# A change to a kernel

A Trainium2 kernel in Tile. Each change is traced through the code before it is run; then its result is given, and at the end why.

## The inputs

From the reference program:

~~~python
D_MODEL = 2048
BATCH = 1
SEQ = 256
DEPTH = 2
GRID_W = 64
HEAD_DIM = 128
NA_HEADS = 4
NA_WIN_ROWS = 8
NA_WIN_COLS = 16
MLA_HEADS = 6
MLA_Q_RANK = 512
MLA_KV_RANK = 256
MLA_NOPE = 128
MLA_ROPE = 64
MLA_V = 128
MLA_Q_BLOCK = 128
ROPE_THETA = 10000.0
SWA_HEADS = 6
SWA_KV_HEADS = 2
SWA_WINDOW = 128
SWA_BLOCK = 128
D_A = NA_HEADS * HEAD_DIM
D_B = MLA_HEADS * MLA_V
D_C = SWA_HEADS * HEAD_DIM
D_MIX = D_A + D_B + D_C
IN_A = 3 * D_A
IN_B = MLA_Q_RANK + MLA_KV_RANK + MLA_ROPE
IN_C = (SWA_HEADS + 2 * SWA_KV_HEADS) * HEAD_DIM
D_IN = IN_A + IN_B + IN_C
D_FF = -(-8 * D_MODEL // (3 * 256)) * 256
DEEPNORM_ALPHA = (2 * DEPTH) ** 0.25
DEEPNORM_BETA = (8 * DEPTH) ** -0.25
LN_EPS = 1e-5
RMS_EPS = 1e-6
NEG_INF = -1e30
kernel_name = "hybrid_parallel_heads_encoder"
_drawn_inputs = setup_inputs
def setup_inputs(seed: int = 0) -> dict:
    key = jax.random.key(seed)
    ks = jax.random.split(key, 20)
    L, D = DEPTH, D_MODEL
    nrm = jax.random.normal
    beta = DEEPNORM_BETA
    col_scale = np.ones((D_IN,), dtype=np.float32)
    col_scale[2 * D_A:3 * D_A] = beta
    v_c0 = IN_A + IN_B + (SWA_HEADS + SWA_KV_HEADS) * HEAD_DIM
    col_scale[v_c0:v_c0 + SWA_KV_HEADS * HEAD_DIM] = beta
    ukv_scale = np.ones((MLA_HEADS, MLA_NOPE + MLA_V), dtype=np.float32)
    ukv_scale[:, MLA_NOPE:] = beta
    ukv_scale = ukv_scale.reshape(-1)
    return {
        "x": nrm(ks[0], (BATCH, SEQ, D), jnp.float32),
        "c": nrm(ks[1], (BATCH, D), jnp.float32),
        "w_ada": nrm(ks[2], (L, D, 6 * D), jnp.float32) * (0.1 * D ** -0.5),
        "b_ada": nrm(ks[3], (L, 6 * D), jnp.float32) * 0.01,
        "w_in": nrm(ks[4], (L, D, D_IN), jnp.float32) * (D ** -0.5) * jnp.asarray(col_scale),
        "na_rpb": nrm(ks[5], (L, NA_HEADS, 2 * NA_WIN_ROWS - 1, 2 * NA_WIN_COLS - 1), jnp.float32) * 0.1,
        "mla_q_norm": 1.0 + 0.02 * nrm(ks[6], (L, MLA_Q_RANK), jnp.float32),
        "mla_kv_norm": 1.0 + 0.02 * nrm(ks[7], (L, MLA_KV_RANK), jnp.float32),
        "mla_w_uq": nrm(ks[8], (L, MLA_Q_RANK, MLA_HEADS * (MLA_NOPE + MLA_ROPE)), jnp.float32) * (MLA_Q_RANK ** -0.5),
        "mla_w_ukv": nrm(ks[9], (L, MLA_KV_RANK, MLA_HEADS * (MLA_NOPE + MLA_V)), jnp.float32) * (MLA_KV_RANK ** -0.5) * jnp.asarray(ukv_scale),
        "swa_sink": nrm(ks[10], (L, SWA_HEADS), jnp.float32) * 0.5,
        "out_norm_g": 1.0 + 0.02 * nrm(ks[11], (L, D_MIX), jnp.float32),
        "w_o": nrm(ks[12], (L, D_MIX, D), jnp.float32) * (D_MIX ** -0.5) * beta,
        "ln1_g": 1.0 + 0.02 * nrm(ks[13], (L, D), jnp.float32),
        "ln1_b": 0.02 * nrm(ks[14], (L, D), jnp.float32),
        "w_gu": nrm(ks[15], (L, D, 2 * D_FF), jnp.float32) * (D ** -0.5),
        "w_down": nrm(ks[16], (L, D_FF, D), jnp.float32) * (D_FF ** -0.5) * beta,
        "ln2_g": 1.0 + 0.02 * nrm(ks[17], (L, D), jnp.float32),
        "ln2_b": 0.02 * nrm(ks[18], (L, D), jnp.float32),
    }
def setup_inputs(seed=0):
    import zlib
    import numpy as np
    out = dict(_drawn_inputs(seed))
    spreads = {}
    factors = {'na_rpb': 3.061,
     'mla_q_norm': 8.0,
     'mla_kv_norm': 6.67,
     'swa_sink': 8.0,
     'out_norm_g': 5.299}
    for name, (base, spread) in spreads.items():
        noise = np.random.default_rng([zlib.crc32(name.encode()), seed]).standard_normal(out[name].shape)
        drawn = base * np.exp(spread * noise) if base else spread * noise
        out[name] = __import__('jax').numpy.asarray(drawn.astype(out[name].dtype))
    for name, factor in factors.items():
        out[name] = (out[name] * factor).astype(out[name].dtype)
    return out
~~~

## The kernel

This version passes the check below. Parts that the changes do not touch are left out, as marked.

~~~python
import math
from contextlib import ExitStack
import numpy as np
import concourse.bass as bass
import concourse.tile as tile
from concourse import mybir
from concourse._compat import with_exitstack
F32 = mybir.dt.float32
F32R = mybir.dt.float32r
AF = mybir.ActivationFunctionType
ALU = mybir.AluOpType
AX = mybir.AxisListType
PSUM = bass.MemoryType.PSUM
P = 128
D = 2048
S = 256
L = 2
KT = D // P
GRID_W = 64
WIN_COLS = 16
A_HEADS = 4
B_HEADS = 6
C_HEADS = 6
C_KV = 2
ROPE = 64
D_FF = 5632
NFF = D_FF // P
FFG = 4
GSZ = NFF // FFG
ALPHA = (2 * L) ** 0.25
LN_EPS = 1e-5
RMS_EPS = 1e-6
BIG = 1e30
SC_AC = 128 ** -0.5
SC_B = 192 ** -0.5
NVEC = 96 + 64 + 4 + 2 + 16
HK = KT // 2
HB, KO = 6, 12
KS, NS = 11, 12
HO, KC = 7, 10
RES = (0, 1, 2, 3, 4, 5, 6, 7, 20, 21, 16, 17, 18, 19)
ROT = (22, 14, 15, 8, 9, 10, 11, 12, 13)
HEAD1 = (20, 21, 16, 17, 18, 19)
def _stream0():
    seq = [(n, k) for k in range(HK) for n in RES]
    for j in range(HK):
        seq += [(ROT[j], k) for k in range(HK)]
        seq += [(n, HK + j) for n in RES]
    seq += [(ROT[HK], k) for k in range(HK)]
    return seq + [(n, k) for n in ROT for k in range(HK, KT)]
def _stream_gu0():
    seq = [(n, k) for k in range(KS) for n in range(HB)]
    for n in range(HB, NS):
        seq += [(n, k) for k in range(KS)]
    for n in range(NS):
        seq += [(n, k) for k in range(KS, KT)]
    return seq
def _stream_head():
    return [(n, k) for k in range(KO) for n in range(HB)] + [(n, k) for n in range(HB) for k in range(KO, KT)]
def _stream_o():
    return [(n, k) for n in range(HO) for k in range(KC)] + [(n, k) for k in range(KC, KT) for n in range(HO)]
def _pieces(t, seq):
    ns, ks = np.array(seq).T
    b = t.reshape(-1, P, KT, P)[ns, :, ks]
    return b.reshape(-1, KT, P, P).transpose(0, 2, 1, 3).reshape(-1, P, KT * P)
T2K, T1K, RAWB, HIB = 28, 31, 4, 4
DEFER = 8
RATE = ((0.19, 0.135, 0.135), (0.04, 0.05, 0.05))
NPOOL = 4
V_ADA, V_LN1G, V_LN1B, V_LN2G, V_LN2B = 0, 96, 112, 128, 144
V_QN, V_KVN, V_GN = 160, 164, 166
C_ID, C_FOLD, C_CS, C_MASK, C_ONES, C_DIST = 0, 128, 256, 512, 576, 704
NCONST = 1088
SLOPES = [float(np.float32(2.0 ** (-8.0 * (i + 1) / C_HEADS))) for i in range(C_HEADS)]
@with_exitstack
def tile_encoder(ctx: ExitStack, tc: tile.TileContext, xT, cB, w_ada, vecs, rpb, sink, consts,
                 w_in, w_va, w_vc, w_uq, w_ukv, w_o, w_gu, w_dn, out):
    nc = tc.nc
    pe, ve, ac, po, sy = nc.tensor, nc.vector, nc.scalar, nc.gpsimd, nc.sync
    cst = ctx.enter_context(tc.tile_pool(name="cst", bufs=1))
    wp = ctx.enter_context(tc.tile_pool(name="wp", bufs=1))
    sb = ctx.enter_context(tc.tile_pool(name="sb", bufs=1))
    ps = ctx.enter_context(tc.tile_pool(name="ps", bufs=1, space=PSUM))
    def t2k(name):
        return sb.tile([P, 512], F32, tag="t2k", bufs=T2K, name=name)
    def t2kr(name):
        return sb.tile([P, 512], F32R, tag="t2k", bufs=T2K, name=name)
    def t1k(name):
        return sb.tile([P, S], F32, tag="t1k", bufs=T1K, name=name)
    def tmp(name, tag="tmp", bufs=6):
        return sb.tile([P, S], F32, tag=tag, bufs=bufs, name=name)
    def small(name, n=2):
        return sb.tile([P, n], F32, tag="small", bufs=24, name=name)
    def pg(name):
        return ps.tile([P, 512], F32, tag="g", bufs=4, name=name)
    def pa(tag, bufs, name):
        return ps.tile([P, 512], F32, tag=tag, bufs=bufs, name=name)
    cs = cst.tile([P, NCONST], F32, name="cs")
    ident = cs[:, C_ID:C_ID + P]
# ... lines 100 to 102 left out
    ones = cs[:, C_ONES:C_ONES + P]
    dist = cs[:, C_DIST:C_DIST + 384]
    cond = cst.tile([P, D], F32, name="cond")
    crow = wp.tile([P, D], F32, tag="raw", bufs=RAWB, name="crow")
    sy.dma_start(out=crow[:1], in_=cB)
    vec = cst.tile([P, L * NVEC], F32, name="vec")
    sy.dma_start(out=vec, in_=vecs)
    snk = cst.tile([P, L * C_HEADS], F32, name="snk")
    nsnk = cst.tile([P, L * C_HEADS], F32, name="nsnk")
    def late_constants():
        sy.dma_start(out=cs, in_=consts)
        sy.dma_start(out=snk, in_=sink)
        ve.tensor_scalar(out=nsnk, in0=snk, scalar1=-1.0, scalar2=None, op0=ALU.mult)
    one = tmp("one")
# ... lines 117 to 120 left out
        ac.activation(out=cond[:, i:i + 512], in_=cb[:], func=AF.Silu)
    eps_ln = cst.tile([P, 1], F32, name="eps_ln")
    ve.memset(eps_ln, LN_EPS / (ALPHA * ALPHA))
    warm = cst.tile([P, 1], F32, name="warm")
    eps_rms = cst.tile([P, 1], F32, name="eps_rms")
    ve.memset(eps_rms, RMS_EPS)
    ax = cst.tile([P, KT, S], F32, name="ax")
    def vcol(l, c, n=1):
        return vec[:, l * NVEC + c:l * NVEC + c + n]
    mods = {}
    for l in range(L):
        for part in range(6):
            mods[l, part] = cst.tile([P, KT], F32, name=f"mod{l}_{part}")
    gate = [None]
    last_mm = [None]
# ... lines 136 to 140 left out
    def ada_group(l, part):
        return 1 if l == 0 and part == 1 else 4 if l == 0 else KT
    def ada_finish(l, part, c0, n):
        m = mods[l, part][:, c0:c0 + n]
        if part in (2, 5):
            ve.tensor_scalar(out=m, in0=m, scalar1=1.0, scalar2=1.0 / ALPHA, op0=ALU.add, op1=ALU.mult)
        elif part in (1, 4):
            ac.activation(out=m, in_=m, func=AF.Copy, bias=1.0)
    def ada(n):
        for _ in range(n):
# ... lines 151 to 153 left out
            w = wp.tile([P, D], F32, tag="raw", bufs=RAWB, name=f"ada{l}_{part}_{k}")
            sy.dma_start(out=w, in_=w_ada[l, part * KT + k])
            with after(gate[0]), tc.high_priority(100 if l == 0 and part < 2 else -1000):
                ve.tensor_tensor_reduce(out=w, in0=w, in1=cond, op0=ALU.mult, op1=ALU.add, scale=1.0,
                                        scalar=vcol(l, V_ADA + part * KT + k), accum_out=mods[l, part][:, k:k + 1])
            g = ada_group(l, part)
# ... lines 160 to 162 left out
    def need(l, part, k=KT - 1):
        g = ada_group(l, part)
        k += g - 1 - k % g
        while (l, part, k) in ada_pending:
            ada(1)
    def pace(us):
        credit[0] += credit[1] * us
        while credit[0] >= 1.0:
            credit[0] -= 1.0
            ada(1)
    uid = [0]
    def raw_ins(i):
        return i.ins if hasattr(i, "ins") else i
    def after(*ins):
        st = ExitStack()
        for i in ins:
            if i is not None:
                st.enter_context(tc.issue_after(i))
        return st
    def wload(src, cols, splits, gates=(), lo_eng=None):
        uid[0] += 1
        u = uid[0]
        pace(5.2 * cols / 2048)
        raw = wp.tile([P, 2048], F32, tag="raw", bufs=RAWB, name=f"raw{u}")
        sy.dma_start(out=raw[:, :cols], in_=src)
        res = []
        c0 = 0
        for i, n in enumerate(splits):
            hi = wp.tile([P, 1024], F32R, tag="hi", bufs=HIB, name=f"hi{u}_{i}")
            lo = wp.tile([P, 1024], F32R, tag="lo", bufs=HIB, name=f"lo{u}_{i}")
            eng = lo_eng[i] if lo_eng else ve
            with after(*gates):
                ac.activation(out=hi[:, :n], in_=raw[:, c0:c0 + n], func=AF.Copy)
                eng.tensor_tensor(out=lo[:, :n], in0=raw[:, c0:c0 + n], in1=hi[:, :n].bitcast(F32), op=ALU.subtract)
            res.append((c0, n, hi, lo))
            c0 += n
        def get(c, n):
            for s0, m, hi, lo in res:
                if s0 <= c and c + n <= s0 + m:
                    return hi[:, c - s0:c - s0 + n], lo[:, c - s0:c - s0 + n]
            raise AssertionError
        return get
    def gemm_t(acc, get, c0, X, kts):
        n = len(kts)
        for run in (range(n),):
            for i in run:
                pe.matmul(acc[:], lhsT=get(c0 + i * P, P)[0], rhs=X[kts[i]][:], start=(i == 0), stop=False)
            for i in run:
                last_mm[0] = raw_ins(pe.matmul(acc[:, :S], lhsT=get(c0 + i * P, P)[1], rhs=X[kts[i]][:, :S],
                                               start=False, stop=(i == n - 1)))
    def gemm_last(acc, get, X, kts):
        ops = []
        for i, k in enumerate(kts):
            h, lo = get(i * P, P)
            ops += [(h, X[k][:, :S]), (h, X[k][:, S:]), (lo, X[k][:, :S])]
        for i, (w, x) in enumerate(ops):
            m_ = pe.matmul(acc[:, :S], lhsT=w, rhs=x, start=(i == 0), stop=(i == len(ops) - 1))
        last_mm[0] = raw_ins(m_)
    def gemm_one(acc, get, c0, X, kts):
        for i, k in enumerate(kts):
            h, lo = get(c0 + i * P, P)
            mm_one(acc, h, lo, X[k], i == 0, i == len(kts) - 1)
    def mm_one(acc, h, lo, x, first, end, **kw):
        m_ = pe.matmul(acc[:, :S], lhsT=h, rhs=x[:, :S], start=first, stop=False, **kw)
        pe.matmul(acc[:, :S], lhsT=h, rhs=x[:, S:], start=False, stop=False, **kw)
        last_mm[0] = raw_ins(pe.matmul(acc[:, :S], lhsT=lo, rhs=x[:, :S], start=False, stop=end, **kw))
        return raw_ins(m_)
    def take(acc, dst, scale=1.0):
        ac.activation(out=dst, in_=acc[:, :S], func=AF.Copy, scale=scale)
    def take_add(acc, dst, scale=1.0):
        ve.scalar_tensor_tensor(out=dst, in0=acc[:, :S], scalar=scale, in1=dst, op0=ALU.mult, op1=ALU.add)
    def combine(acc, dst, scale=1.0):
        t = tmp(f"cmb{uid[0]}")
        if isinstance(scale, float):
            ac.activation(out=t, in_=acc[:, S:], func=AF.Copy, scale=scale)
        else:
            ac.activation(out=t, in_=acc[:, S:], func=AF.Identity, scale=scale)
        ve.scalar_tensor_tensor(out=dst, in0=acc[:, :S], scalar=scale, in1=t, op0=ALU.mult, op1=ALU.add)
    def combine_add(acc, dst, scale=1.0):
        t = tmp(f"cma{uid[0]}")
        ac.activation(out=t, in_=acc[:, S:], func=AF.Copy, scale=scale)
        po.tensor_tensor(out=dst, in0=dst, in1=t, op=ALU.add)
        ve.scalar_tensor_tensor(out=dst, in0=acc[:, :S], scalar=scale, in1=dst, op0=ALU.mult, op1=ALU.add)
    def split(u, dst):
        ac.activation(out=dst[:, :S], in_=u, func=AF.Copy)
        return ve.tensor_tensor(out=dst[:, S:], in0=u, in1=dst[:, :S].bitcast(F32), op=ALU.subtract)
    def token_stat(sums, n, cols, st):
        for j, s_ in enumerate(sums):
            for h in range(2):
                c = cols[j] + h
                last_mm[0] = raw_ins(pe.matmul(st[:, c:c + 1], lhsT=s_[:, h * P:(h + 1) * P], rhs=n, start=True,
                                               stop=True))
    inv = {}
    for nm in (512, 256, 768, 2048):
        inv[nm] = cst.tile([P, 1], F32, name=f"inv{nm}")
        ve.memset(inv[nm], 1.0 / nm)
    def rms_bcast(sumsq, n, name, between):
        st = pa("y", 1, f"st_{name}")
        token_stat([sumsq], inv[n], [0], st)
        r = small(f"r_{name}")
        ac.activation(out=r, in_=st[:, 0:2], func=AF.Sqrt, bias=eps_rms[:, 0:1], scale=1.0)
        ve.reciprocal(out=r, in_=r)
        dg = tmp(f"dg_{name}", "dg", 2)
        for h in range(2):
            ve.tensor_scalar(out=dg[:, h * P:(h + 1) * P], in0=ident, scalar1=r[:, h:h + 1], scalar2=None,
                             op0=ALU.mult)
        between()
        bc = pa("y", 1, f"bc_{name}")
        pe.matmul(bc[:, :S], lhsT=ones, rhs=dg[:], start=True, stop=True)
        return bc
    def acc_sq(acc_tile, src, first, name):
        if first:
            ac.activation(out=acc_tile, in_=src, func=AF.Square)
        else:
            t = tmp(name)
            ac.activation(out=t, in_=src, func=AF.Square)
            ve.tensor_tensor(out=acc_tile, in0=acc_tile, in1=t, op=ALU.add)
    def attend_start(name, score, bias, nsink, sinkcol):
        pace(3.0)
# ... lines 282 to 285 left out
        pp = sb.tile([P, 2, S], F32, tag="pp", bufs=2, name=f"pp_{name}")
        for t in range(2):
            st = sc[:, t * S:(t + 1) * S]
            if bias is None:
                ve.tensor_reduce(out=mn[:, t:t + 1], in_=st, axis=AX.X, op=ALU.min)
                src = st
            else:
                ve.tensor_tensor_reduce(out=pp[:, t], in0=st, in1=bias(t), op0=ALU.add, op1=ALU.min,
                                        scale=1.0, scalar=3.0e38, accum_out=mn[:, t:t + 1])
                src = pp[:, t]
            if nsink is not None:
                ve.tensor_tensor(out=mn[:, t:t + 1], in0=mn[:, t:t + 1], in1=nsink, op=ALU.min)
            ac.activation(out=pp[:, t], in_=src, func=AF.Exp, scale=-1.0, bias=mn[:, t:t + 1],
                          accum_out=rs[:, t:t + 1])
        if nsink is not None:
            es = small(f"es_{name}")
            ac.activation(out=es, in_=mn, func=AF.Exp, scale=1.0, bias=sinkcol)
            ve.tensor_tensor(out=rs, in0=rs, in1=es, op=ALU.add)
        ve.reciprocal(out=rs, in_=rs)
        for t in range(2):
            ve.tensor_scalar(out=pp[:, t], in0=pp[:, t], scalar1=rs[:, t:t + 1], scalar2=None, op0=ALU.mult)
        return pp
    def attend_end(name, pp, V, vcol0, yacc):
        ptp = pa("pt", 1, f"ptp_{name}")
        for b in range(2):
            for t in range(2):
                pe.transpose(out=ptp[:, b * S + t * P:b * S + (t + 1) * P], in_=pp[:, t, b * P:(b + 1) * P],
                             identity=ident)
        pt = sb.tile([P, 512], F32, tag="pts", bufs=2, name=f"pt_{name}")
        ac.activation(out=pt, in_=ptp, func=AF.Copy)
        for b in range(2):
            pe.matmul(yacc, lhsT=V[b][:, vcol0:vcol0 + P], rhs=pt[:, b * S:(b + 1) * S],
                      start=(b == 0), stop=(b == 1))
    def qk_score(q, k):
        def f(sc):
            for t in range(2):
                pe.matmul(sc[:, t * S:(t + 1) * S], lhsT=q[:, t * P:(t + 1) * P], rhs=k[:], start=True, stop=True)
        return f
    def first_x(k):
        ada(2)
        if k % 4 == 0:
            sy.dma_start(out=ax[:, k:k + 4], in_=xT[:, k:k + 4])
        u = tmp(f"u0_{k}")
        ac.activation(out=u, in_=ax[:, k], func=AF.Identity, scale=mods[0, 1][:, k:k + 1],
                      bias=mods[0, 0][:, k:k + 1])
        xk = t2kr(f"X0_{k}")
        split(u, xk)
        return xk
    def rms_scale_split(raws, bc, gcol, name):
        res = []
        for i, r in enumerate(raws):
            ve.scalar_tensor_tensor(out=r, in0=r, scalar=gcol(i), in1=bc[:, :S], op0=ALU.mult, op1=ALU.mult)
            y = t2kr(f"{name}_{i}")
            split(r, y)
            res.append(y)
        return res
    live = [None]
    def spin(name, n):
        d_ = pa("s", 2, f"spin{name}")
        with after(last_mm[0]):
            for _ in range(n):
                pe.matmul(d_[:], lhsT=live[0][:, :P], rhs=live[0][:], start=True, stop=True)
    def ln_and_next(l, which, s1, s2, last, q1, a1):
        gb = V_LN1G if which == 1 else V_LN2G
        st = pa("y", 1, f"lnst{l}_{which}")
        spin(f"a{l}_{which}", 6)
        token_stat([s1, s2], inv[2048], [0, 2], st)
        spin(f"b{l}_{which}", 6)
        m = sb.tile([P, 8], F32, tag="lnsm", bufs=2, name=f"lnm{l}_{which}")
        ac.activation(out=m[:, 4:6], in_=st[:, 0:2], func=AF.Square)
        ve.tensor_tensor(out=m[:, 4:6], in0=st[:, 2:4], in1=m[:, 4:6], op=ALU.subtract)
        ac.activation(out=m[:, 6:8], in_=m[:, 4:6], func=AF.Sqrt, bias=eps_ln[:, 0:1], scale=1.0)
        ve.reciprocal(out=m[:, 0:2], in_=m[:, 6:8])
        ve.scalar_tensor_tensor(out=m[:, 2:4], in0=st[:, 0:2], scalar=-1.0, in1=m[:, 0:2],
                                op0=ALU.mult, op1=ALU.mult)
        dg = sb.tile([P, 512], F32, tag="pts", bufs=2, name=f"lndg{l}_{which}")
        bcr = pa("pt", 1, f"lnbr{l}_{which}")
        bcn = pa("y", 1, f"lnbn{l}_{which}")
        for i in range(4):
            d_ = dg[:, i * P:(i + 1) * P]
            if i < 2:
                ve.tensor_scalar(out=d_, in0=ident, scalar1=m[:, i:i + 1], scalar2=None, op0=ALU.mult)
            else:
                ac.activation(out=d_, in_=ident, func=AF.Copy, scale=m[:, i:i + 1])
            if i % 2 == 1:
                last_mm[0] = raw_ins(pe.matmul((bcr if i == 1 else bcn)[:, :S], lhsT=ones,
                                               rhs=dg[:, (i - 1) * P:(i + 1) * P], start=True, stop=True))
        spin(f"c{l}_{which}", 7)
        gates = [(q1, a1), ()]
        if last:
            sbc = sb.tile([P, 512], F32, tag="pts", bufs=2, name="lnsbc")
            ac.activation(out=sbc[:, :S], in_=bcr[:, :S], func=AF.Copy)
            ac.activation(out=sbc[:, S:], in_=bcn[:, :S], func=AF.Copy)
            split_ = KT - NPOOL
            order = list(range(split_))
            for i in range(NPOOL):
                order.insert(3 * i + 2, split_ + i)
            done = set()
            for k in order:
                t = tmp(f"lt{l}_{which}_{k}")
                if k >= split_:
                    po.tensor_tensor(out=t, in0=ax[:, k], in1=sbc[:, :S], op=ALU.mult)
                    po.tensor_tensor(out=t, in0=t, in1=sbc[:, S:], op=ALU.add)
                else:
                    ve.tensor_tensor(out=t, in0=ax[:, k], in1=bcr[:, :S], op=ALU.mult)
                    ve.tensor_tensor(out=t, in0=t, in1=bcn[:, :S], op=ALU.add)
                ac.activation(out=ax[:, k], in_=t, func=AF.Identity, scale=vcol(l, gb + k), bias=vcol(l, gb + KT + k))
                done.add(k)
                j = k - k % 2
                if j in done and j + 1 in done:
                    sy.dma_start(out=out[:, j:j + 2], in_=ax[:, j:j + 2])
            return None, None, None
        sc_, sh_ = (mods[l, 4], mods[l, 3]) if which == 1 else (mods[l + 1, 1], mods[l + 1, 0])
        cf = cst.tile([P, 2, KT], F32, tag="cf", bufs=2, name=f"cf{l}_{which}")
        lg, lb = vcol(l, gb, KT), vcol(l, gb + KT, KT)
        def coef(k0, n):
            a_, b_ = cf[:, 0, k0:k0 + n], cf[:, 1, k0:k0 + n]
            ve.tensor_tensor(out=a_, in0=lg[:, k0:k0 + n], in1=sc_[:, k0:k0 + n], op=ALU.mult)
            ve.tensor_tensor(out=b_, in0=lb[:, k0:k0 + n], in1=sc_[:, k0:k0 + n], op=ALU.mult)
            ve.tensor_tensor(out=b_, in0=b_, in1=sh_[:, k0:k0 + n], op=ALU.add)
        by_k = l == 0 and which == 1
        if not by_k:
            coef(0, KT)
        Xn = {}
        actg = [None]
        def make(k):
            if by_k and k % 4 == 0:
                need(l, 4, k)
                need(l, 3, k)
                coef(k, 4)
            t = tmp(f"lt{l}_{which}_{k}")
            ve.tensor_tensor(out=t, in0=ax[:, k], in1=bcr[:, :S], op=ALU.mult)
            t, t_ = ax[:, k], t
            ve.tensor_tensor(out=t, in0=t_, in1=bcn[:, :S], op=ALU.add)
            u = tmp(f"lu{l}_{which}_{k}")
            xk = t2kr(f"X{l}_{which}_{k}")
            g_, b_ = cf[:, 0, k:k + 1], cf[:, 1, k:k + 1]
            if k < 2:
                a_ = raw_ins(ac.activation(out=xk[:, :S], in_=t, func=AF.Identity, scale=g_, bias=b_))
                if k == 0:
                    actg[0] = a_
                ve.tensor_scalar(out=u, in0=t, scalar1=g_, scalar2=b_, op0=ALU.mult, op1=ALU.add)
                i_ = ve.tensor_tensor(out=xk[:, S:], in0=u, in1=xk[:, :S].bitcast(F32), op=ALU.subtract)
            else:
                ac.activation(out=u, in_=t, func=AF.Identity, scale=g_, bias=b_)
                i_ = split(u, xk)
            later.append((k, l, gb))
            if k == 1:
                gates[1] = (raw_ins(i_), actg[0])
            if k == KT - 1:
                gate[0] = raw_ins(i_)
            Xn[k] = xk
            return xk
        return make, Xn, gates
    later = []
    def affine(n):
        for _ in range(min(n, len(later))):
            k, l_, gb = later.pop(0)
            ac.activation(out=ax[:, k], in_=ax[:, k], func=AF.Identity, scale=vcol(l_, gb + k),
                          bias=vcol(l_, gb + KT + k))
    def residual(l, acc, n, gate_, s1, s2, final, name, one=False):
        if final and (n == KT - 1 or one):
            ve.scalar_tensor_tensor(out=ax[:, n], in0=acc[:, :S], scalar=gate_, in1=ax[:, n], op0=ALU.mult, op1=ALU.add)
        else:
            t = tmp(f"rt_{name}")
            ac.activation(out=t, in_=acc[:, S:], func=AF.Identity, scale=gate_)
            po.tensor_tensor(out=ax[:, n], in0=ax[:, n], in1=t, op=ALU.add)
            ve.scalar_tensor_tensor(out=ax[:, n], in0=acc[:, :S], scalar=gate_, in1=ax[:, n], op0=ALU.mult, op1=ALU.add)
        if final:
            if n == 0:
                ac.activation(out=s1, in_=ax[:, n], func=AF.Copy)
                ac.activation(out=s2, in_=ax[:, n], func=AF.Square)
            else:
                q = tmp(f"rq_{name}")
                i1 = ac.activation(out=q, in_=ax[:, n], func=AF.Square)
                (ve if n == KT - 1 or one else po).tensor_tensor(out=s1, in0=s1, in1=ax[:, n], op=ALU.add)
                d1 = ve.tensor_tensor(out=s2, in0=s2, in1=q, op=ALU.add)
                return raw_ins(d1), raw_ins(i1)
        return None
    allk = list(range(KT))
    made, X, gates = first_x, {}, None
    class Stream:
        def __init__(self, seq, src, name, gates=None, one=False, x=None):
            self.seq, self.src, self.name, self.gates, self.x = seq, src, name, gates, x
            self.pos, self.at, self.cur, self.one = 0, -1, None, one
        def mm(self, acc, n, k, first, end, **kw):
            assert self.seq[self.pos] == (n, k)
            self.load()
            i = self.pos
            h, lo = self.cur((i % KT) * P, P)
            self.pos += 1
            x = (X if self.x is None else self.x)[k]
            if self.one:
                return mm_one(acc, h, lo, x, first, end, **kw)
            pe.matmul(acc[:], lhsT=h, rhs=x[:], start=first, stop=False)
            last_mm[0] = raw_ins(pe.matmul(acc[:, :S], lhsT=lo, rhs=x[:, :S], start=False, stop=end))
        def load(self):
            i = self.pos
            if i % KT == 0 and i != self.at:
                self.at = i
                g_ = self.gates[min(i // KT, 1)] if self.gates else ()
                self.cur = wload(self.src[i // KT], 2048, (1024, 1024), g_)
        def tile(self, n, k0, k1, acc=None):
            acc = pg(f"{self.name}_{n}_{k0}") if acc is None else acc
            for k in range(k0, k1):
                self.mm(acc, n, k, k == k0, k == k1 - 1)
            return acc
    def head_block(src, made, gates, name):
        accs = [pg(f"{name}_{i}") for i in range(4)] + [pa("s", 2, f"{name}_{i}") for i in range(4, HB)]
        st = Stream(_stream_head(), src, name, gates)
        for n, k in st.seq:
            st.load()
            if k not in X:
                X[k] = made(k)
            st.mm(accs[n], n, k, k == 0, k == KT - 1)
        return accs
    st_in = Stream(_stream0(), w_in[0], "in0", one=True)
    for l in range(L):
        def w_in_tile(n, dst, scale=1.0):
            if l == 0:
                take_add(st_in.tile(n, HK, KT), dst, scale)
                return
            get = wload(w_in[l, HB + n - sum(h < n for h in HEAD1)], 2048, (1024, 1024))
            affine(2)
            acc = pg(f"in{l}_{n}")
            gemm_t(acc, get, 0, X, allk)
            combine(acc, dst, scale)
        def product(acc, get, c0, X_, kts, dst, scale=1.0):
            gemm_one(acc, get, c0, X_, kts)
            take(acc, dst, scale)
        class VProj:
            def __init__(self, src, width, npieces, name):
                self.src, self.width, self.per, self.name, self.acc = src, width, KT // npieces, name, None
# ... lines 519 to 535 left out
            def done(self):
                for h in range(2):
                    v = t2k(f"V{self.name}{l}_{h}")
                    ac.activation(out=v[:, :self.width], in_=self.acc[h][:, :self.width], func=AF.Copy)
                    self.V[h] = v
            V = None
# ... lines 542 to 545 left out
        nba = sb.tile([P, A_HEADS, 384], F32, tag="nba", bufs=1, name=f"nba{l}")
# ... lines 547 to 565 left out
        def square(n):
            if n >= 20:
                acc_sq(sqk, ckv[n - 20], n == 20, f"sqkt{l}_{n}")
            elif n >= 16:
                acc_sq(sqq, cq[n - 16], n == 16, f"sqqt{l}_{n}")
        def x_of(k):
            X[k] = made(k)
            return X[k]
        if l == 0:
# ... lines 575 to 577 left out
            def rows(k):
                for i, n in enumerate(RES):
                    kw = dict(skip_group_check=True)
                    if k == 0 and i % 2:
                        with after(opened):
                            st_in.mm(res[n], n, k, False, False, **kw)
                        continue
                    opened = st_in.mm(res[n], n, k, k == 0, k == KT - 1, **kw)
            def first_half(j):
                n = ROT[j]
                half = rot[:, j % 2 * S:(j % 2 + 1) * S]
                take(st_in.tile(n, 0, HK, half), dst[n][0], dst[n][1])
# ... lines 590 to 603 left out
        else:
            sy.dma_start(out=nba, in_=rpb[l])
            X = {}
# ... lines 607 to 611 left out
        def w_in_(n):
            return lambda: w_in_tile(n, *dst[n])
# ... lines 614 to 618 left out
        Y = [None] * KT
# ... lines 620 to 637 left out
        def vcol_(c):
            return vcol(l, c)
        def head_a(h):
            return attend_start(f"a{l}_{h}", qk_score(qa[h], ka[h]),
                                lambda t: nba[:, h, (2 - 2 * t) * GRID_W:(6 - 2 * t) * GRID_W], None, None)
        def normed(ys, sq, n, gcol, name, tail):
            if tail[0]:
                tail[0]()
            bc = rms_bcast(sq, n, name, tail[1])
            res_ = rms_scale_split(ys, bc, gcol, "Y" + name)
            if tail[2]:
                tail[2]()
            return res_
        def rotary_key():
            w_in_tile(22, kr)
            ve.tensor_tensor(out=kr, in0=kr, in1=cossin, op=ALU.mult)
# ... lines 654 to 657 left out
        ac.activation(out=kpe, in_=kpp[:, :S], func=AF.Copy)
# ... lines 659 to 664 left out
        def k_b():
            get = wload(w_ukv[l, :, 0:1536], 1536, (768, 768))
            for h in range(B_HEADS):
                acc = pg(f"kn{l}_{h}")
                k_ = t1k(f"kn{l}_{h}")
                product(acc, get, h * 256, Xkv, [0, 1], k_)
                kn.append(k_)
        def v_b():
            vb = sb.tile([P, 2, 768], F32, tag="nba", bufs=1, name=f"vb{l}")
            Vb.extend(vb[:, h] for h in range(2))
            get = wload(w_ukv[l, :, 1536:3072], 1536, (768, 768))
            for h in range(2):
                for j in range(2):
                    acc = pg(f"vb{l}_{h}_{j}")
                    o = acc[:, :384]
                    for k in range(2):
                        hi, lo = get(k * 768 + j * 384, 384)
                        xh = Xkv[k][:, h * P:(h + 1) * P]
                        xl = Xkv[k][:, S + h * P:S + (h + 1) * P]
                        pe.matmul(o, lhsT=xh, rhs=hi, start=(k == 0), stop=False)
                        pe.matmul(o, lhsT=xh, rhs=lo, start=False, stop=False)
                        pe.matmul(o, lhsT=xl, rhs=hi, start=False, stop=(k == 1))
                    ac.activation(out=Vb[h][:, j * 384:(j + 1) * 384], in_=o, func=AF.Copy)
        qn, qp = {}, {}
        def q_pair(g):
            def f():
                get = wload(w_uq[l, g], 2048, (1024, 1024))
                for j in range(2):
                    h = 2 * g + j
                    acc = pg(f"qn{l}_{h}")
                    qn[h] = t1k(f"qn{l}_{h}")
                    product(acc, get, (2 * j) * 512, Xq, [0, 1, 2, 3], qn[h], -SC_B)
                    acc = pg(f"qp{l}_{h}")
                    qp[h] = t1k(f"qp{l}_{h}")
                    product(acc, get, (2 * j + 1) * 512, Xq, [0, 1, 2, 3], qp[h], -SC_B)
                    ve.tensor_tensor(out=qp[h], in0=qp[h], in1=cossin, op=ALU.mult)
            return f
        def head_b(h):
            def score(sc):
                for t in range(2):
                    o = sc[:, t * S:(t + 1) * S]
                    pe.matmul(o, lhsT=qn[h][:, t * P:(t + 1) * P], rhs=kn[h][:], start=True, stop=False)
                    pe.matmul(o, lhsT=qp[h][:, t * P:(t + 1) * P], rhs=kpe[:], start=False, stop=True)
            return attend_start(f"b{l}_{h}", score, None, None, None)
        def values_c():
            vc_.piece(1)()
            vc_.done()
# ... lines 712 to 714 left out
        weave("b", B_HEADS, head_b, Vb, lambda h: h * P, 4, [q_pair(1), q_pair(2)] + fc[4:8],
              (None, vc_.piece(0), values_c))
        so = Stream(_stream_o(), w_o[l], f"o{l}", one=l == 0, x=Y)
        oacc = {}
        def o_part(n, tag, bufs, k0=0, k1=KC):
            def f():
                if k0 == 0:
                    oacc[n] = pa(tag, bufs, f"oh{l}_{n}")
                for k in range(k0, k1):
                    so.mm(oacc[n], n, k, k == 0, False)
            return f
        def head_c(h):
            nb = sb.tile([P, 384], F32, tag="nbc", bufs=2, name=f"nbc{l}_{h}")
            po.tensor_scalar(out=nb, in0=dist, scalar1=SLOPES[h], scalar2=None, op0=ALU.mult)
            return attend_start(f"c{l}_{h}", qk_score(qc[h], kc[h // (C_HEADS // C_KV)]),
                                lambda t: nb[:, (1 - t) * P:(1 - t) * P + S],
                                nsnk[:, l * C_HEADS + h:l * C_HEADS + h + 1],
                                snk[:, l * C_HEADS + h:l * C_HEADS + h + 1])
        hk_ = KC // 2
        weave("c", C_HEADS, head_c, vc_.V, lambda h: h // (C_HEADS // C_KV) * P, 10,
              [o_part(0, "g", 4), o_part(1, "g", 4), o_part(2, "g", 4, 0, hk_), o_part(2, "g", 4, hk_, KC),
               o_part(3, "g", 4, 0, hk_), o_part(3, "g", 4, hk_, KC)],
              (o_part(4, "s", 2), o_part(5, "s", 2), o_part(6, "pt", 1)))
        affine(KT)
        s1, s2 = t1k(f"s1_{l}_1"), t1k(f"s2_{l}_1")
        for k in range(KC, KT):
            for n in range(HO):
                so.mm(oacc[n], n, k, False, k == KT - 1)
        for n in range(KT):
            need(l, 2, KT - 1 if l else n)
            if n == KT - 4:
                need(l, 3, KT - 1 if l else KT - 1 - DEFER // 2)
                credit[1] = 0.0
            if n < HO:
                acc = oacc[n]
            else:
                get = wload(w_o[l, n], 2048, (1024, 1024))
                acc = pg(f"o{l}_{n}")
                if n == KT - 1 or l == 0:
                    gemm_last(acc, get, Y, allk)
                else:
                    gemm_t(acc, get, 0, Y, allk)
            r_ = residual(l, acc, n, mods[l, 2][:, n:n + 1], s1, s2, True, f"o{l}_{n}", l == 0)
            if n == KT - 3:
                lastr = r_
        live[0] = Y[KT - 1]
        made, X, gates = ln_and_next(l, 1, s1, s2, False, *lastr)
        X = {}
        parts = {}
        if l == 0:
            accs = [pg(f"gu0_h{i}") for i in range(4)] + [pa("s", 2, f"gu0_h{i}") for i in range(4, HB)]
            st_gu = Stream(_stream_gu0(), w_gu[0], "gu0", gates, one=True)
            for k in range(KS):
                for n in range(HB):
                    st_gu.load()
                    if k not in X:
                        X[k] = made(k)
                    st_gu.mm(accs[n], n, k, k == 0, k == KS - 1)
            for n in range(NS):
                parts[n] = t1k(f"gup{n}")
                take(accs[n] if n < HB else st_gu.tile(n, 0, KS), parts[n])
                if n >= HB - 1:
                    k0, k1 = [KS + (KT - KS) * (n - HB + i) // (NS - HB) for i in (1, 2)]
                    for k in range(k0, min(k1, KT)):
                        X[k] = made(k)
        else:
            head = head_block(w_gu[l], made, gates, f"gu{l}_h")
        mix = {}
        for g in range(FFG):
            credit[1] = RATE[l][1 if g == 0 else 2]
            H = []
            for j in range(GSZ):
                f = g * GSZ + j
                hs = []
                for w in range(2):
                    if 2 * f + w in parts:
                        u = parts[2 * f + w]
                        take_add(st_gu.tile(2 * f + w, KS, KT), u)
                        hs.append(u)
                        continue
                    if 2 * f + w < HB and l:
                        acc = head[2 * f + w]
                    else:
                        get = wload(w_gu[l, 2 * f + w], 2048, (1024, 1024))
                        acc = pg(f"gu{l}_{f}_{w}")
                        gemm_t(acc, get, 0, X, allk)
                    u = t1k(f"gu{l}_{f}_{w}")
                    combine(acc, u)
                    hs.append(u)
                if 2 * f >= NS:
                    affine(2)
                ac.activation(out=hs[0], in_=hs[0], func=AF.Silu)
                ve.tensor_tensor(out=hs[1], in0=hs[0], in1=hs[1], op=ALU.mult)
                hk = t2kr(f"H{l}_{f}")
                split(hs[1], hk)
                H.append(hk)
                if g == FFG - 1:
                    for n in range(2 * j, min(2 * j + 2, KT)):
                        need(l, 5, KT - 1 if l else n)
                        ve.scalar_tensor_tensor(out=ax[:, n], in0=mix[n], scalar=mods[l, 5][:, n:n + 1],
                                                in1=ax[:, n], op0=ALU.mult, op1=ALU.add)
            c1 = (GSZ + 1) // 2
            credit[1] = RATE[l][2]
            if g == FFG - 1:
                s1, s2 = t1k(f"s1_{l}_2"), t1k(f"s2_{l}_2")
            for n in range(KT):
                if g == FFG - 1 and n == 2:
                    ac.activation(out=warm, in_=eps_ln, func=AF.Sqrt)
                if g == FFG - 1 and n == KT - 5:
                    if l + 1 < L:
                        need(l + 1, 0)
                        need(l + 1, 1)
                    credit[1] = 0.0
                get = wload(w_dn[l, g, n], GSZ * P, (c1 * P, (GSZ - c1) * P))
                acc = pg(f"dn{l}_{g}_{n}")
                if g == FFG - 1 and n == KT - 1:
                    gemm_last(acc, get, H, list(range(GSZ)))
                else:
                    gemm_t(acc, get, 0, H, list(range(GSZ)))
                if g < FFG - 1:
                    if g == 0:
                        mix[n] = t1k(f"mix{l}_{n}")
                        combine(acc, mix[n])
                    else:
                        combine_add(acc, mix[n])
                    continue
                r_ = residual(l, acc, n, mods[l, 5][:, n:n + 1], s1, s2, g == FFG - 1, f"dn{l}_{g}_{n}")
                if n == KT - 3:
                    lastr = r_
        live[0] = H[GSZ - 1]
        made, X, gates = ln_and_next(l, 2, s1, s2, l == L - 1, *lastr)
_OUT = (P, KT, S)
def _feature_cols(a):
    a = np.asarray(a)
    return a.reshape(-1, P).T
def _lhs_tiles(w):
    k, n = w.shape
    t = w.reshape(k // P, P, n // P, P).transpose(2, 1, 0, 3)
    return np.ascontiguousarray(t).reshape(n // P, P, k)
def _pack(inp):
    f = {k: np.asarray(v) for k, v in inp.items()}
    a = {}
    a["xT"] = np.ascontiguousarray(f["x"][0].T.reshape(KT, P, S).transpose(1, 0, 2))
# ... lines 858 to 875 left out
    con[:, C_FOLD:C_FOLD + P] = np.tile(np.eye(ROPE), (2, 2))
# ... lines 877 to 884 left out
    con[:, C_MASK:C_MASK + GRID_W] = np.tile(np.where(inside, 0.0, BIG), (2, 1))
# ... lines 886 to 890 left out
    for l in range(L):
# ... lines 892 to 899 left out
        else:
            t = t[list(HEAD1) + [n for n in range(t.shape[0]) if n not in HEAD1]]
            t[:HB] = _pieces(t, _stream_head())
        w_in.append(t)
# ... lines 904 to 931 left out
_ORDER = ["xT", "cB", "w_ada", "vecs", "rpb", "sink", "consts", "w_in", "w_va", "w_vc", "w_uq",
          "w_ukv", "w_o", "w_gu", "w_dn"]
def kernel(**inputs):
# ... lines 935 to 939 left out
    for nm in _ORDER:
        arr = packed[nm]
        arrays[f"in_{nm}"] = arr
        args.append(nc.dram_tensor(f"in_{nm}", arr.shape, mybir.dt.from_np(arr.dtype), kind="ExternalInput").ap())
    args.append(nc.dram_tensor("out_0", _OUT, F32, kind="ExternalOutput").ap())
# ... lines 945 to 950 left out
~~~

## The check

Each version is built for the chip and then run in the instruction-level simulator with its race detector on. The run must end, and the outputs must be finite and agree with the reference within bounds. A version can fail by a data race, a semaphore race, a deadlock, NaN or inf, wrong values, a read of memory that it has not written, or a refusal by the build. The simulator fills memory that was never written with NaN and refuses most reads of bytes that still belong to an earlier tile. Tile gives a tile its slot at its first write; tiles of one tag take their slots in the order in which the code first writes them, while other ready work may be reordered; a deadlock over slots is found when the kernel is built.

## Change 1, to the kernel above

~~~diff
--- before.py
+++ after.py
@@ -210,12 +210,14 @@
             for i in run:
                 last_mm[0] = raw_ins(pe.matmul(acc[:, :S], lhsT=get(c0 + i * P, P)[1], rhs=X[kts[i]][:, :S],
                                                start=False, stop=(i == n - 1)))
-    def gemm_last(acc, get, X, kts):
+    def gemm_last(acc, get, X, kts, between=None):
         ops = []
         for i, k in enumerate(kts):
             h, lo = get(i * P, P)
             ops += [(h, X[k][:, :S]), (h, X[k][:, S:]), (lo, X[k][:, :S])]
         for i, (w, x) in enumerate(ops):
+            if between and i == len(ops) - 12:
+                between()
             m_ = pe.matmul(acc[:, :S], lhsT=w, rhs=x, start=(i == 0), stop=(i == len(ops) - 1))
         last_mm[0] = raw_ins(m_)
     def gemm_one(acc, get, c0, X, kts):
@@ -345,11 +347,26 @@
         with after(last_mm[0]):
             for _ in range(n):
                 pe.matmul(d_[:], lhsT=live[0][:, :P], rhs=live[0][:], start=True, stop=True)
-    def ln_and_next(l, which, s1, s2, last, q1, a1):
+    stat = {}
+    def ln_sums(l, which, pairs, first, end):
+        if first:
+            stat[0] = pa("y", 1, f"lnst{l}_{which}")
+        for j, pair in enumerate(pairs):
+            for c in range(4):
+                with after(opened_[0] if first and j == 0 and c else None):
+                    m_ = raw_ins(pe.matmul(stat[0][:, c:c + 1], lhsT=pair[c // 2][:, c % 2 * P:(c % 2 + 1) * P],
+                                           rhs=inv[2048], start=first and j == 0 and c == 0,
+                                           stop=end and j == len(pairs) - 1, skip_group_check=True))
+                if first and j == 0 and c == 0:
+                    opened_[0] = m_
+        last_mm[0] = m_
+    opened_ = [None]
+    def ln_and_next(l, which, ends, last, q1, a1):
         gb = V_LN1G if which == 1 else V_LN2G
-        st = pa("y", 1, f"lnst{l}_{which}")
-        spin(f"a{l}_{which}", 6)
-        token_stat([s1, s2], inv[2048], [0, 2], st)
+        ln_sums(l, which, [(ax[:, KT - 2], ends[KT - 2])], False, False)
+        spin(f"a{l}_{which}", 1)
+        ln_sums(l, which, [(ax[:, KT - 1], ends[KT - 1])], False, True)
+        st = stat[0]
         spin(f"b{l}_{which}", 6)
         m = sb.tile([P, 8], F32, tag="lnsm", bufs=2, name=f"lnm{l}_{which}")
         ac.activation(out=m[:, 4:6], in_=st[:, 0:2], func=AF.Square)
@@ -358,18 +375,11 @@
         ve.reciprocal(out=m[:, 0:2], in_=m[:, 6:8])
         ve.scalar_tensor_tensor(out=m[:, 2:4], in0=st[:, 0:2], scalar=-1.0, in1=m[:, 0:2],
                                 op0=ALU.mult, op1=ALU.mult)
-        dg = sb.tile([P, 512], F32, tag="pts", bufs=2, name=f"lndg{l}_{which}")
         bcr = pa("pt", 1, f"lnbr{l}_{which}")
-        bcn = pa("y", 1, f"lnbn{l}_{which}")
+        bcn = pa("s", 2, f"lnbn{l}_{which}")
         for i in range(4):
-            d_ = dg[:, i * P:(i + 1) * P]
-            if i < 2:
-                ve.tensor_scalar(out=d_, in0=ident, scalar1=m[:, i:i + 1], scalar2=None, op0=ALU.mult)
-            else:
-                ac.activation(out=d_, in_=ident, func=AF.Copy, scale=m[:, i:i + 1])
-            if i % 2 == 1:
-                last_mm[0] = raw_ins(pe.matmul((bcr if i == 1 else bcn)[:, :S], lhsT=ones,
-                                               rhs=dg[:, (i - 1) * P:(i + 1) * P], start=True, stop=True))
+            last_mm[0] = raw_ins(pe.matmul((bcr if i < 2 else bcn)[:, i % 2 * P:(i % 2 + 1) * P],
+                                           lhsT=m[:, i:i + 1].to_broadcast([P, P]), rhs=ident, start=True, stop=True))
         spin(f"c{l}_{which}", 7)
         gates = [(q1, a1), ()]
         if last:
@@ -444,7 +454,7 @@
             ac.activation(out=ax[:, k], in_=ax[:, k], func=AF.Identity, scale=vcol(l_, gb + k),
                           bias=vcol(l_, gb + KT + k))
     def residual(l, acc, n, gate_, s1, s2, final, name, one=False):
-        if final and (n == KT - 1 or one):
+        if final and (n >= KT - 2 or one):
             ve.scalar_tensor_tensor(out=ax[:, n], in0=acc[:, :S], scalar=gate_, in1=ax[:, n], op0=ALU.mult, op1=ALU.add)
         else:
             t = tmp(f"rt_{name}")
@@ -458,7 +468,9 @@
             else:
                 q = tmp(f"rq_{name}")
                 i1 = ac.activation(out=q, in_=ax[:, n], func=AF.Square)
-                (ve if n == KT - 1 or one else po).tensor_tensor(out=s1, in0=s1, in1=ax[:, n], op=ALU.add)
+                if n >= KT - 2:
+                    return q
+                (ve if one or n == KT - 3 else po).tensor_tensor(out=s1, in0=s1, in1=ax[:, n], op=ALU.add)
                 d1 = ve.tensor_tensor(out=s2, in0=s2, in1=q, op=ALU.add)
                 return raw_ins(d1), raw_ins(i1)
         return None
@@ -740,6 +752,9 @@
         for k in range(KC, KT):
             for n in range(HO):
                 so.mm(oacc[n], n, k, False, k == KT - 1)
+        ends = {}
+        def sums_in():
+            ln_sums(l, 1, [(s1, s2)], True, False)
         for n in range(KT):
             need(l, 2, KT - 1 if l else n)
             if n == KT - 4:
@@ -750,15 +765,17 @@
             else:
                 get = wload(w_o[l, n], 2048, (1024, 1024))
                 acc = pg(f"o{l}_{n}")
-                if n == KT - 1 or l == 0:
-                    gemm_last(acc, get, Y, allk)
+                if n >= KT - 2 or l == 0:
+                    gemm_last(acc, get, Y, allk, sums_in if n == KT - 1 else None)
                 else:
                     gemm_t(acc, get, 0, Y, allk)
             r_ = residual(l, acc, n, mods[l, 2][:, n:n + 1], s1, s2, True, f"o{l}_{n}", l == 0)
             if n == KT - 3:
                 lastr = r_
+            elif n > KT - 3:
+                ends[n] = r_
         live[0] = Y[KT - 1]
-        made, X, gates = ln_and_next(l, 1, s1, s2, False, *lastr)
+        made, X, gates = ln_and_next(l, 1, ends, False, *lastr)
         X = {}
         parts = {}
         if l == 0:
@@ -780,6 +797,7 @@
         else:
             head = head_block(w_gu[l], made, gates, f"gu{l}_h")
         mix = {}
+        silu = [None]
         for g in range(FFG):
             credit[1] = RATE[l][1 if g == 0 else 2]
             H = []
@@ -803,7 +821,7 @@
                     hs.append(u)
                 if 2 * f >= NS:
                     affine(2)
-                ac.activation(out=hs[0], in_=hs[0], func=AF.Silu)
+                silu[0] = raw_ins(ac.activation(out=hs[0], in_=hs[0], func=AF.Silu))
                 ve.tensor_tensor(out=hs[1], in0=hs[0], in1=hs[1], op=ALU.mult)
                 hk = t2kr(f"H{l}_{f}")
                 split(hs[1], hk)
@@ -817,9 +835,13 @@
             credit[1] = RATE[l][2]
             if g == FFG - 1:
                 s1, s2 = t1k(f"s1_{l}_2"), t1k(f"s2_{l}_2")
+                ends = {}
+                def sums_in():
+                    ln_sums(l, 2, [(s1, s2)], True, False)
             for n in range(KT):
                 if g == FFG - 1 and n == 2:
-                    ac.activation(out=warm, in_=eps_ln, func=AF.Sqrt)
+                    with after(silu[0]):
+                        ac.activation(out=warm, in_=eps_ln, func=AF.Sqrt)
                 if g == FFG - 1 and n == KT - 5:
                     if l + 1 < L:
                         need(l + 1, 0)
@@ -827,8 +849,8 @@
                     credit[1] = 0.0
                 get = wload(w_dn[l, g, n], GSZ * P, (c1 * P, (GSZ - c1) * P))
                 acc = pg(f"dn{l}_{g}_{n}")
-                if g == FFG - 1 and n == KT - 1:
-                    gemm_last(acc, get, H, list(range(GSZ)))
+                if g == FFG - 1 and n >= KT - 2:
+                    gemm_last(acc, get, H, list(range(GSZ)), sums_in if n == KT - 1 else None)
                 else:
                     gemm_t(acc, get, 0, H, list(range(GSZ)))
                 if g < FFG - 1:
@@ -841,8 +863,10 @@
                 r_ = residual(l, acc, n, mods[l, 5][:, n:n + 1], s1, s2, g == FFG - 1, f"dn{l}_{g}_{n}")
                 if n == KT - 3:
                     lastr = r_
+                elif n > KT - 3:
+                    ends[n] = r_
         live[0] = H[GSZ - 1]
-        made, X, gates = ln_and_next(l, 2, s1, s2, l == L - 1, *lastr)
+        made, X, gates = ln_and_next(l, 2, ends, l == L - 1, *lastr)
 _OUT = (P, KT, S)
 def _feature_cols(a):
     a = np.asarray(a)
~~~

### Trace

1. Hunks in order.
- `gemm_last` gains `between`, called 12 matmuls before the end.
- `token_stat`/`st` in `ln_and_next` becomes `ln_sums`, writing columns 0..3 of a "y" tile. `spin a` drops to 1 matmul.
- `dg` (tag "pts") goes. `bcn` moves from tag "y" (1) to tag "s" (2), and the broadcasts use `m[:, i:i + 1].to_broadcast([P, P])` as lhsT.
- `residual`: n >= 14 takes the direct path and returns `q` (tag "tmp", 6). n = 13 adds s1 on `ve`.
- o loop: `ends`, `sums_in`, and `gemm_last` for n >= 14.
- `silu[0]` orders the `warm` activation.
- The down loop gets the same `ends`/`sums_in`; both `ln_and_next` calls change.

2. `between` position. o: 16 × 3 = 48 ops, so the call falls at i = 36. Down: 11 × 3 = 33 ops, call at i = 21. `acc` is in a "g" bank and `stat[0]` in the "y" bank, so the start flags cannot meet. `last_mm[0]` is overwritten after the loop. Closed.

3. Accumulation in `stat[0]`. Does column 1 add onto old data? Only (j=0, c=0) has start=True. The PSUM page of the Trainium skill says that this clears the bits of the whole 2 KiB bank over the written quadrants, and M = 128 writes all four. Columns 1..3 then find clear bits and overwrite. `with after(opened_[0] ...)` keeps them behind it, and c=0 itself gets `after(None)`, which adds nothing. Later pairs accumulate: (s1, s2), (ax14, q14), (ax15, q15). Columns 0,1 are the sums' halves and 2,3 the squares' halves, matching `st[:, 0:2]` and `st[:, 2:4]`.

4. Completeness of the sums. n=0 initialises s1, s2; n=1..13 add; 14 and 15 return q before the adds. `sums_in` runs inside n=15's gemm, after residual 13 is traced, so Tile sees the read after its writers. Total 14 + 1 + 1 = 16 blocks. `lastr` is set at 13 with a pair, and `ends[14]`, `ends[15]` are set. q14 stays live across at most a couple of further "tmp" tiles, within 6. Closed.

5. Broadcast. out[i, j] = sum_p m[p]·ident[p, j] = m[j], with lhsT [128, 128] at step 0 and rhs [128, 128], out columns 0..127 or 128..255. Values are right and each half is its own single-matmul group; a second start clears only bits. Both operands are F32 in SBUF. The Trainium skill does not say that a zero step in the stationary operand is illegal; no failure is claimed from it.

6. PSUM: g 4, s 2, y 1, pt 1 = 8 banks. Who else uses "s" while `bcn` lives? First-write order in "s" after the o phase: spin a, spin b, `bcn`, spin c, then `accs` 4 and 5 (`pa("s", 2, f"gu0_h{i}") for i in range(4, HB)`). `bcn` is read by `make(k)` for every k to 15: `ve.tensor_tensor(out=t, in0=t_, in1=bcn[:, :S], op=ALU.add)`. Previously it sat in "y", away from these accumulators.

7. Slots for layer 0, which=1. `bcn` holds one "s" bank and spin c the other; spin c ends, `accs[4]` takes that bank. `accs[5]` is first written at (n=5, k=0), stream position 5. It needs either `bcn` released (all of make 0..15 done) or `accs[4]` released (its `take`, after k=10 at position 64).

8. Can `accs[4]` finish first, if PE work is reordered? Each `wload` serves 16 positions through two hi/lo tiles, of 8 positions each. HIB = 4 covers pieces 0 and 1, positions 0..31. Piece 2's first hi needs a hi slot. The first hi tile of piece 0 is still to be read by position 5. Piece 0's second tile covers positions 8..15, including position 11, which is (5, 1) and belongs to `accs[5]` too. Piece 1 holds positions 17, 23 and 29, again n=5: tiles 16..23 and 24..31 both contain one. All four hi tiles are pinned by `accs[5]`. Position 64 lies in piece 4, so `accs[4]` cannot finish.

9. Can the makes all run ahead, releasing `bcn`? X tiles and ax do not need weights, so makes 0..11 might be hoisted. For l=0, which=1, `by_k` is true: `make(12)` calls `need(l, 4, k)`, `need(l, 3, k)` and `coef(12, 4)`. The o loop at n=12 only asks `need(l, 3, ... KT - 1 - DEFER // 2)`, which is index 11, then sets `credit[1] = 0.0`, so nothing is paced later. The queue order in `ada` is left out, but part 3's columns 12..15 are not asked for by then, and `b_` in `coef` needs `sh_`.

10. When is `make(12)` traced? In the n loop, n=6 gives k0=11, k1=12; n=7 gives k0=12, k1=13. By then tiles 6 and 7 were streamed: 66 + 22 = 88 positions, pieces 0..5 loaded. The ada row uses tag "raw" with RAWB = 4. Raws 0 and 1 are split and free, while raws 2, 3, 4, 5 fill the four slots and wait for hi/lo slots. So the ada rows of `make(12)` get no slot until piece 2 is split.

11. Could `bcn` reads 13..15 and 12 avoid `coef`? The add for k=12 does not read `cf`, but `u` (tag "tmp") for k=12 is first written by an activation whose scale is `cf`. `t` of k=13 comes after it in the same tag, so it cannot be written before. Hence the `bcn` reads of 13..15 wait for the ada rows.

12. The cycle: `accs[5]` first matmul → release of `bcn` → make 13..15 → u12 → `coef(12, 4)` → ada rows → raw slot → split of piece 2 → hi slot → matmuls of `accs[5]`. It closes whatever ready work is reordered. In plain program order it closes earlier still: k=0's matmul of n=5 waits for k=15's add. `head_block` in layer 1 has the same "s" shape.

13. Remaining places: the `warm` activation's added edge points backward to the last Silu on the same engine, so no cycle. In the last `ln_and_next`, nothing needs "s" after spin c, so it is unharmed.

14. Weighing: values and sums hold up. The move of `bcn` into "s" beside two long-lived accumulators gives a slot cycle in the first layer's gate/up phase, on every schedule. The forecast is a deadlock, likely found while building.

Verdict before the run: it deadlocks (chance of passing: 5 in 100).

### Result

The version deadlocked.

~~~text
DeadlockException: Deadlock detected!
Tile nbc1_2_14035 (needed by I-14036, InstTensorScalarPtr from kernel.py::740) is waiting for a slot of tag 'nbc' of pool 'sb' (bufs=2); all of that tag's slots are held by nbc1_0_13920, nbc1_1_13971.
Tile gu0_h5_4171 (needed by I-4208, InstMatmult from kernel.py::228) is waiting for a slot of tag 's' of pool 'ps' (bufs=2); all of that tag's slots are held by gu0_h4_4170, lnbn0_1_4152.
Tile hi53_0_4344 (needed by I-4346, InstActivation from kernel.py::195) is waiting for a slot of tag 'hi' of pool 'wp' (bufs=4); all of that tag's slots are held by hi51_0_4174, hi51_1_4178, hi52_0_4259, hi52_1_4263.
Tile ada0_4_12_4619 (needed by I-4620, InstDMACopy from kernel.py::155) is waiting for a slot of tag 'raw' of pool 'wp' (bufs=4); all of that tag's slots are held by raw53_4342, raw54_4416, raw55_4501, raw56_4584.
If the tiles on a line above must be live at the same time, raise bufs= for their tag or give some of them another tag.
  line 969, in kernel: with tile.TileContext(nc) as tc:
~~~

## Trying a fix

Step 12 has the cycle: gu0_h5 waits beside gu0_h4 and lnbn0_1, hi53_0 behind hi51 and hi52, ada0_4_12 behind raw53 to raw56. The nbc line is layer 1's, downstream. `bcn` needs a slot no accumulator wants: "y", free once `st` is read into `m`.

~~~diff
--- before.py
+++ after.py
@@ -377,5 +377,5 @@
                                 op0=ALU.mult, op1=ALU.mult)
         bcr = pa("pt", 1, f"lnbr{l}_{which}")
-        bcn = pa("s", 2, f"lnbn{l}_{which}")
+        bcn = pa("y", 1, f"lnbn{l}_{which}")
         for i in range(4):
             last_mm[0] = raw_ins(pe.matmul((bcr if i < 2 else bcn)[:, i % 2 * P:(i % 2 + 1) * P],
~~~

With `bcn` in "y", both "s" banks are free after spin c, so gu0_h4 and gu0_h5 open together. `bcn` waits only for the reads of `stat[0]`, which `m` needs anyway. PSUM stays at eight banks. The early `stat[0]` in the down loop follows the completed makes. What remains is a fault hidden by the build stop, in the split statistics group or in the zero-step `lhsT`; both look right on paper, so a pass is likely. Chance of passing: 87 in 100.

The patched version passed the check.

The run confirms that moving `bcn` to "y" removes the fault; it was not on a chip, and it tested the other hunks only together. The try calls "y" "a slot no accumulator wants", but `stat[0]` accumulates there; the point is that its last reader writes the `m` columns that `bcn` needs. The patch cures the fault for the check. It takes back one line and keeps the other hunks, and the same line serves `head_block`.

## Why change 1 failed

By the stated Tile behaviour, a tile holds its slot until its last reader, and a first write waits for a free slot. A deadlock follows where its last read depends on a later tile of its tag that can get no slot until this one is released. Before the change, `bcn` lay in "y", behind an `st` finished once `m` was computed, and the next phase's first accumulators did not use "y", so both "s" banks were free for them after the spins. With `bcn` in "s", `gu0_h5` had to wait for its bank, while the last reads of `bcn` waited, through `coef(12, 4)`, the ada rows, the raw slots and the hi slots, for matmuls into `gu0_h5`.

On a chip. The build stops while the instructions are being ordered, so no program exists and nothing reaches a chip.

The trace in hindsight. Steps 7 to 12 decided it and hold: the pinned positions, the four raws and the wait through `coef(12, 4)` recount correctly. Step 9 rested partly on the left-out `ada`; the message settles that the row of part 4, column 12 was still unloaded. Step 5's doubt about the zero-step `lhsT` is settled for build and simulator, since the patched version keeps `to_broadcast([P, P])`. Step 12 noted the same shape in `head_block`; the patched version has no `bcn` in "s" there, and whether that place alone would deadlock was not run. The trace did not foresee the "nbc" line, which is layer 1's and likely a consequence and not part of the cycle.

To carry over. When a long-lived PSUM tile moves to another tag, list the next tiles of that tag, count its slots, and check that its last reader does not depend, through weight, staging or temporary slots, on the first write of a tile that has to wait for its slot. A later tile that finds another slot free does no harm by that.
